# A change to a kernel

A Trainium2 kernel in raw Bass. Each change is traced through the code before it is run; then its result is given, and at the end why.

## The inputs

From the reference program:

~~~python
D_MODEL = 2048
BATCH = 1
SEQ = 256
DEPTH = 1
MIX_WIDTH = D_MODEL
POOL_WIDTH = MIX_WIDTH // 2
POOL_WINDOWS = (2, 4, 8, 16)
POOL_GROUP = POOL_WIDTH // len(POOL_WINDOWS)
ATTN_WIDTH = MIX_WIDTH - POOL_WIDTH
HEAD_DIM = 128
N_HEADS = ATTN_WIDTH // HEAD_DIM
DILATED_PATTERNS = ((128, 1), (512, 4), (2048, 16))
MAX_WINDOW = max(w for w, _ in DILATED_PATTERNS)
Q_BLOCK = 128
IN_WIDTH = POOL_WIDTH + 3 * ATTN_WIDTH
D_FF = 4 * D_MODEL
NORM_EPS = 1e-6
N_BRANCH = 4
BRANCH_WIDTH = 512
EPS = 1e-6
N_MOD = 6
DA_HEADS = 4
DA_QK_DIM = 64
DA_V_DIM = 128
N_BUCKETS = 32
MAX_DISTANCE = 128
ML_HEADS = 4
ML_DIM = 128
ML_CONV = 4
GLA_HEADS = 4
GLA_DK = 64
GLA_DV = 128
GLA_RANK = 16
GLA_TAU = 16.0
CHUNK = 64
S5_CH = 16
S5_GROUPS = BRANCH_WIDTH // S5_CH
S5_STATE = 64
FFN_HIDDEN = -(-(8 * D_MODEL) // (3 * 256)) * 256
DA_QK_W = DA_HEADS * 2 * DA_QK_DIM
DA_V_W = DA_HEADS * DA_V_DIM
ML_W = ML_HEADS * ML_DIM
GLA_K_W = GLA_HEADS * GLA_DK
GLA_V_W = GLA_HEADS * GLA_DV
def setup_inputs(seed=0):
    out = dict(first_inputs(seed))
    for name, value in second_inputs(seed + 1).items():
        if name != "x":
            out[name + "_2"] = value
    return out
def setup_inputs(seed=0):
    import zlib
    import numpy as np
    out = dict(_drawn_inputs(seed))
    spreads = {}
    factors = {'ada_b_2': 3.315,
     'norm_g_2': 7.569,
     'gla_ba_2': 6.012,
     's5_a_re_2': 64.0,
     's5_a_im_2': 64.0,
     's5_log_dt_2': 64.0,
     's5_b_re_2': 64.0,
     's5_b_im_2': 64.0,
     's5_c_re_2': 64.0,
     's5_c_im_2': 64.0,
     's5_glu_b_2': 64.0,
     'b_gate_2': 36.443,
     'rel_bias_2': 7.784}
    for name, (base, spread) in spreads.items():
        noise = np.random.default_rng([zlib.crc32(name.encode()), seed]).standard_normal(out[name].shape)
        drawn = base * np.exp(spread * noise) if base else spread * noise
        out[name] = __import__('jax').numpy.asarray(drawn.astype(out[name].dtype))
    for name, factor in factors.items():
        out[name] = (out[name] * factor).astype(out[name].dtype)
    return out
~~~

## The kernel

This version passes the check below. Parts that the changes do not touch are left out, as marked.

~~~python
from contextlib import ExitStack
import numpy as np
import concourse.bass as bass
from concourse import mybir
F32 = mybir.dt.float32
F32R = mybir.dt.float32r
ALU = mybir.AluOpType
ACT = mybir.ActivationFunctionType
AX_X = mybir.AxisListType.X
P = 128
S = 256
D = 2048
KT = D // P
# ... lines 14 to 16 left out
UK = 2
COLS = 512
FT = COLS // P
RAW = 4
LEAD = 4
UA = KT // UK
UB = FT // UK
D_FF = 4 * D
FFN = 5632
# ... lines 26 to 32 stand in the diff
UG = UA // 2
OUT_ORDER = [(c, UG * half + q) for c, half in OUT_GROUPS for q in ((2, 3, 0, 1) if (c, half) == (0, 0) else range(UG))]
OUT_LAST = [UG * OUT_GROUPS.index((c, 1)) + UG - 1 for c in range(4)]
R_END_H = H_FFN + 3 * FFN_SUPER
POOL_WINDOWS = (2, 4, 8, 16)
POOL_PAD = max(POOL_WINDOWS)
# ... lines 39 to 46 stand in the diff
    POOL_BUFS[_g] = [(_next + i) % 2 for i in range(POOL_WINDOWS[_g].bit_length() - 1)]
    _next = 1 - POOL_BUFS[_g][-1]
POOL_END = {50: 2, 53: 3, 57: 0, 58: 1}
SCORES_AT = (25, 28, 31, 34, 41, 44, 47, 50)
# ... lines 51 to 55 left out
LAM_INIT = 0.8 - 0.6 * float(np.exp(-0.3 * 0))
# ... lines 57 to 75 left out
ADA_RING = 4
# ... lines 77 to 97 left out
WIDE_K, WIDE_COLS = 2 * UK, COLS // 2
IN2_SLOT = {}
_slot = 0
# ... lines 101 to 127 left out
X_PIECES = ((0, 2), (2, 4), (4, 8), (8, 16))
# ... lines 129 to 143 left out
def s5_in_blocks(inputs):
    blocks = np.zeros((S5_TILES, 8, S5_CH, 2, 4, 2, S5_STATE), np.float32)
    for part, n in enumerate(("s5_b_re_2", "s5_b_im_2")):
        b = np.reshape(inputs[n], (S5_TILES, 4, 2, S5_STATE, S5_CH))
# ... lines 148 to 150 left out
    return blocks.reshape(S5_TILES, P, 2 * 4 * P)
def small_columns(inputs):
    w = np.reshape(inputs["w_in_2"], (SMALL_UNITS, SMALL_K, P, -1)).transpose(0, 2, 1, 3)
    o = np.zeros((SMALL_UNITS, P, SMALL_K, P), np.float32)
    for at, col, n in ((0, COL_GATES, BR_HEADS), (32, COL_GATES + BR_HEADS, BR_HEADS), (64, COL_GLA_A, GLA_RANK)):
        o[:, :, :, at:at + n] = w[:, :, :, col:col + n]
    return o
def wide_columns(inputs):
# ... lines 159 to 164 stand in the diff
    p = np.arange(P)[:, None]
    for qt, (at, keys) in enumerate(((0, P), (P, S))):
        d = qt * P + p - np.arange(keys)[None, :]
        n = np.zeros(d.shape)
# ... lines 169 to 171 left out
        c["dist"][:, at:at + keys] = np.where(n > 0, -d, NEG)
    j, t = np.arange(P)[:, None], np.arange(P)[None, :]
    for i, level in enumerate(GLA_LEVELS):
        c["levels"][:, i * P:(i + 1) * P] = ((t // level) % 2 == 1) & (j // level == t // level - 1)
    c["causal"][:] = np.where(j >= t, 0.0, NEG)
    for g, w in enumerate(POOL_WINDOWS):
        c["poolfix"][:, g * POOL_PAD:(g + 1) * POOL_PAD] = w / np.minimum(np.arange(POOL_PAD) + 1, w)
# ... lines 179 to 185 left out
    large = exact + (np.log(np.maximum(n, 1) / exact) / np.log(MAX_DISTANCE / exact) * (N_BUCKETS - exact)).astype(int)
    bucket = np.where(n < exact, n, np.minimum(large, N_BUCKETS - 1))
# ... lines 188 to 192 left out
    return np.concatenate([c[n] for n in CONST], axis=1)
SEMS = """first_in first_hi const_in gain_turned gain_ready vec_in tokens_in small_in x_turned cs_ready lam_sums exps_ready
bias_psum bias_copied bias_in hi_ready lo_ready unit_done drained0 drained1 sq_ready sq_summed sum_ready
var_ready std_ready hop_hi hop_ready tok_sums tok_var tok_guess half_done inv_psum xT_ready gain_rows wide_in mix_read
pool_w_in pool_summed pooled pool_psum pool_ready a_scores a_masked a_negmax a_exp a_probs a_probsT_psum a_probsT
a_out_psum a_out hid_sq hid_turned hid_hi hid_ready ada_used mod_summed mod_ready gates_ready d_scores
d_masked d_negmax d_exp d_probs d_probsT_psum d_probsT d_out_psum d_out branch_ready hn_sq hn_sum
hn_var hn_std m_conv m_silu m_absz m_log m_rows m_bc m_BT m_qk m_A m_E m_S m_ST_psum m_ST m_out_psum
# ... lines 201 to 208 stand in the diff
    sem = {n: ctx.enter_context(nc.semaphore(n)) for n in SEMS}
    x_in = [ctx.enter_context(nc.semaphore(f"x_in{i}")) for i in range(4)]
    raw_landed = [ctx.enter_context(nc.semaphore(f"raw_landed{i}")) for i in range(RAW)]
    ada_landed = [ctx.enter_context(nc.semaphore(f"ada_landed{i}")) for i in range(ADA_RING)]
    drained = [sem["drained0"], sem["drained1"]]
# ... lines 214 to 216 left out
    hop = sb("hop_part", [P, KT, 2, S], F32R)
    hop_hi, hop_lo = hop[:, :, 0], hop[:, :, 1]
    hid_hi = sb("hid_hi_part", [P, 2, FT, S], F32R)
    hid_lo = sb("hid_lo_part", [P, 2, FT, S], F32R)
    w_raw = sb("w_raw", [P, RAW, UK, COLS])
    w_hi = sb("w_hi", [P, LEAD, UK, COLS], F32R)
    w_lo = sb("w_lo", [P, LEAD, UK, COLS], F32R)
# ... lines 224 to 257 left out
    SETS = [(PS[0], PS[1]), (PS[2], PS[3])]
# ... lines 259 to 264 left out
    def T(t, n=None):
        return arena[:, t, :] if n is None else arena[:, t:t + n, :]
    def flat(ap):
        return ap.rearrange("p a b -> p (a b)")
# ... lines 269 to 318 left out
    SUM_X, SUM_MLP, SUM_MID, SUM_Y, SUM_MIX, SUM_FFN, SUM_POOL, SUM_HEADS = range(8)
    SUM_BRANCH = {1: SUM_POOL, 2: SUM_HEADS}
    def inverse(i, t):
        return tok_inv[:, TT * i + t:TT * i + t + 1]
    def units(w):
        return w.rearrange("(q k p) n -> q p k n", p=P, k=UK)
    w_in, w_out, w_up, w_down = (units(a[n][0]) for n in ("w_in", "w_out", "w_up", "w_down"))
# ... lines 326 to 335 left out
    def _(sp):
        def load_x(i):
            k0, k1 = X_PIECES[i]
            sp.dma_start(T(XT + k0, k1 - k0), x_by_dim[:, k0:k1]).then_inc(x_in[i], 16)
# ... lines 340 to 342 left out
        def load(R, j, src, cond=True):
            if cond:
                sp.wait_ge(sem["lo_ready"], R * 8 + (j - RAW + 1))
            sp.dma_start(w_raw[:, j % RAW], src).then_inc(raw_landed[j % RAW], 16)
        def load_gate_rows(g):
            sp.wait_ge(sem["gate_bias"], g + 1)
            sp.dma_start(gate_raw, a["b_gate_2"][0][g // 4, part(g % 4)].partition_broadcast(P)).then_inc(sem["gate_rows_in"], 16)
# ... lines 350 to 361 left out
        sp.dma_start(vecs[:, 0:KT], columns[:, 0:KT]).then_inc(sem["vec_in"], 16)
        first = slice(IN_ORDER[0] * COLS, (IN_ORDER[0] + 1) * COLS)
        sp.dma_start(w_raw[:, 0, 0], w_in[0, :, 0, first]).then_inc(sem["first_in"], 16)
        sp.dma_start(w_raw[:, 0, 1], w_in[0, :, 1, first]).then_inc(raw_landed[0], 16)
        load_x(1)
        for q in range(1, RAW):
            load(0, q, w_in[q, :, :, first], cond=False)
            if q < 3:
                load_x(q + 1)
        sp.dma_start(vecs[:, KT:], columns[:, KT:]).then_inc(sem["tokens_in"], 16)
        for g in range(2):
            for j in range(4 * UA):
                if g == 0 and j < RAW:
# ... lines 375 to 381 stand in the diff
                    sp.dma_start(const[:], consts).then_inc(sem["const_in"], 16)
        for j in range(4 * UA):
            ada(ADA_OUT, j, G_OUT, ada_cols(G_OUT))
            c, q = OUT_ORDER[j]
            load(R_OUT, j, w_out[q, :, :, c * COLS:(c + 1) * COLS])
        for q in range(UA):
            load(R_MLP, q, w_up[q, :, :, 0:COLS])
# ... lines 389 to 409 left out
        def load_small(q):
            sp.wait_ge(sem["lo_ready"], in2_before(3, q))
            for k in range(0, SMALL_K, UK):
                sp.dma_start(small(w_raw, q)[:, k:k + UK], small_in[q, :, k:k + UK]).then_inc(raw_landed[q], 16)
        for c, q in IN2_UNITS:
# ... lines 415 to 419 left out
            else:
                col = in2_col(c)
                if (c, q) >= (4, 0):
                    sp.wait_ge(sem["lo_ready"], in2_before(c, q))
# ... lines 424 to 468 left out
    def _(pe):
        def mm(o, w, r, start=True, stop=True):
            return nc.tensor.matmul(o, w, r, start=start, stop=stop, skip_group_check=True)
        def unit(R, j, s, hi, lo, k0, first, last, ftiles=FT):
            pe.wait_ge(sem["lo_ready"], R * 8 + (j + 1))
            slot = j % LEAD
# ... lines 475 to 481 left out
            m.then_inc(sem["unit_done"], 1)
        def early_unit(j, s, last):
            def place(f):
                return SETS[s][f // 2][:, (f % 2) * S:(f % 2 + 1) * S], slice(f * P, (f + 1) * P)
            slot = j % LEAD
# ... lines 487 to 494 left out
            pe.wait_ge(sem["hi_ready"], R_IN * 8 + (j + 1))
            for k in range(1 if j == 0 else 0, UK):
                high(k)
            pe.wait_ge(sem["lo_ready"], R_IN * 8 + (j + 1))
# ... lines 499 to 502 left out
            m.then_inc(sem["unit_done"], 1)
        def token_unit(R, j, s, hi, lo, k0, first, last):
            pe.wait_ge(sem["lo_ready"], R * 8 + (j + 1))
            slot = j % LEAD
# ... lines 507 to 512 left out
            m.then_inc(sem["unit_done"], 1)
        def token_half(j, s, t, hi, lo, k0, first, last, keep=0):
            o, rows = SETS[s][t][:], slice(t * P, (t + 1) * P)
            wh, wl = (held(b, j) for b in (hid_hi, hid_lo)) if j < keep else (b[:, j % LEAD] for b in (w_hi, w_lo))
# ... lines 517 to 521 left out
        def chunk(R, j0, H, s, hi=hop_hi, lo=hop_lo, nu=UA, ftiles=FT, ready=None, between=None):
# ... lines 523 to 529 left out
        def token_chunk(R, j0, H, s, hi=hop_hi, lo=hop_lo, nu=UA, ready=None, between=None):
            pe.wait_ge(drained[s], H + 1)
            for q in range(nu):
                if ready:
                    ready(q)
                token_unit(R, j0 + q, s, hi, lo, UK * q, q == 0, q == nu - 1)
                if between:
                    between(j0 + q)
        def wide_chunk(c, between):
            for q in range(UA):
                i, k0 = IN2_SLOT[c] + q // (UA // 2), WIDE_K * q % KT
                if q % (UA // 2) == 0:
                    pe.wait_ge(drained[i % 2], H_IN2 + i // 2 + 1)
                pe.wait_ge(sem["lo_ready"], in2_done(c, q))
                wh, wl = (flat(w[:, q % LEAD]).rearrange("p (k n) -> p k n", k=WIDE_K) for w in (w_hi, w_lo))
                tiles = [(SETS[i % 2][f], k, slice(f * P, (f + 1) * P)) for f in range(2) for k in range(WIDE_K)]
                for o, k, cols in tiles:
                    mm(o[:], wh[:, k, cols], flat(hop[:, k0 + k]), start=k0 + k == 0, stop=False)
                for o, k, cols in tiles:
# ... lines 549 to 554 stand in the diff
                pe.wait_ge(sem["var_ready"], n - 1)
            for t in range(TT):
                m = mm(PS[4][:, t:t + 1], T(BRANCH_SQ[n])[:, t * P:(t + 1) * P], ones[:, 0:1])
            m.then_inc(sem["sum_ready"], 1)
        def normed(n):
            return lambda q: pe.wait_ge(sem["hop_ready"], HOP[n] + UK * (q + 1))
# ... lines 561 to 574 left out
        def scores(o, q, k):
            mm(o[:, 0:P], q[:, 0:P], k[:, 0:P])
            return mm(o[:, P:CW], q[:, P:S], k[:, 0:S])
# ... lines 578 to 581 left out
        def weighted_values(o, v, pt):
            mm(o[:, 0:S], v[:, 0:P], pt[:, 0:S], stop=False)
            return mm(o[:, P:S], v[:, P:S], pt[:, S:CW], start=False)
        def turn_pair(o, src):
# ... lines 586 to 592 stand in the diff
            for g, bank in zip(groups, banks):
                pe.wait_ge(sem["pooled"], POOL_ORDER.index(g) + 1)
                for f in range(2):
                    for c in range(2):
                        m = mm(PS[bank][:, f * S:(f + 1) * S], pool_w[:, 2 * g + c, f * P:(f + 1) * P], T(2 * g + c),
                               start=c == 0 and f == 0, stop=c == 1)
                m.then_inc(sem["pool_psum"], 1)
        def first_mixer(u):
            if u == 14:
                pe.wait_ge(sem["inverse_ready"], 1)
                for t in range(TT):
                    m = mm(PS[4][:, t * P:(t + 1) * P], ones[:], span(46, t * P, P))
                m.then_inc(sem["inv_psum"], 1)
            if u == 17:
                pe.wait_ge(drained[0], H_IN + 2)
                pe.wait_ge(sem["const_in"], 16)
                pe.wait_ge(sem["small_in"], 16 * N_SMALL)
                mm(PS[4][0:BR_HEADS, 0:384], bias_table, C("rowsel", n=384)[BROWS, :]).then_inc(sem["bias_psum"], 1)
# ... lines 611 to 635 left out
                pool_product(POOL_ORDER[2:4], (6, 7))
        pe.wait_ge(drained[0], H_IN + 1)
        for q in range(UA):
            normed(0)(q)
# ... lines 640 to 646 stand in the diff
                if i == 0:
                    stored(7)
                for h in range(2):
                    g = 2 * i + h
# ... lines 651 to 654 left out
            for c in range(3):
                if u == OUT_LAST[c] + (3 if c == 0 else 2):
                    i = OUT_GROUPS.index((c, 1))
# ... lines 658 to 671 left out
        def down(R, j0, H, s0, par, ready, between=None):
# ... lines 673 to 676 left out
        def last_rows(q):
            if q == 3:
                pe.wait_ge(drained[1], H_MLP + 1)
# ... lines 680 to 687 left out
        token_chunk(R_MLP, 0, H_MLP, 0, ready=last_rows)
        with pe.Fori(0, MLP_SUPER // 2 - 1) as i:
            R, H = R_MLP + 1 + 4 * i, H_MLP + 5 * i
# ... lines 691 to 694 left out
        R, H = R_MLP + 29, H_MLP + 35
        token_chunk(R, 0, H, 1)
        down(R, 8, H + 1, 0, 0, MLP_SUPER - 1, between=turn_at(11, MLP_SUPER - 1))
        def turn_half(n, t, src):
            pe.wait_ge(sem["rows_ready"], ROW_SETS[n] + t + 1)
# ... lines 700 to 706 left out
        def turn_rest(n, c, src):
            pe.wait_ge(sem["rows_ready"], ROW_SETS[n] + c + 1)
            pe.wait_ge(sem["xT_ready"], KEPT[n] + STAGGER + 2 * (c - 1))
            turn_chunk(n, c, src, ((4, 5), (6, 7))[c % 2])
        def staggered_chunk(n, R, H, src, between=None):
            pe.wait_ge(drained[0], H + 1)
            for t in range(TT):
                for q in range(STAGGER):
                    if t == 0:
                        if q == 3:
                            turn_half(n, 1, src)
                        pe.wait_ge(sem["lo_ready"], R * 8 + (q + 1))
# ... lines 719 to 722 left out
                    if t == 1:
                        m.then_inc(sem["unit_done"], 1)
            for q in range(STAGGER, UA):
                pe.wait_ge(sem["hop_ready"], HOP[n] + UK * (q + 1))
# ... lines 727 to 730 left out
        def tiled_down(R, j0, H, hi, lo, before_last=None):
            for t in range(TT):
                for q in range(STAGGER):
                    n, k = 2 + q // UB, q % UB
                    if t == 0:
                        if k == 0:
                            pe.wait_ge(drained[n % 2], H + 1)
                        pe.wait_ge(sem["lo_ready"], R * 8 + (j0 + q + 1))
# ... lines 739 to 741 left out
                    if t == 1:
                        m.then_inc(sem["unit_done"], 1)
# ... lines 744 to 756 left out
        pe.wait_ge(drained[1], H_IN2 + IN2_SLOT[3] // 2 + 1)
        for q in range(SMALL_UNITS):
            pe.wait_ge(sem["lo_ready"], in2_done(3, q))
# ... lines 760 to 765 left out
            m.then_inc(sem["unit_done"], 2)
        def attention_steps(h):
            def steps(u):
                q = u % UA
                if q == 0:
                    for c in range(2):
                        pe.wait_ge(drained[c], H_IN2 + 4 - c)
# ... lines 773 to 847 left out
        def gla_steps(u):
            if u % 4 == 2 and u // 4 < GLA_STEPS:
# ... lines 850 to 855 left out
                q0, k0 = (28, 30) if level == 0 else (44, 46)
# ... lines 857 to 908 left out
        def s5_steps(g):
            for t in range(S5_TILES):
                slot = S5_SLOT[t]
# ... lines 912 to 939 left out
                pe.wait_ge(sem["merged_kept"], n)
# ... lines 941 to 945 left out
            m.then_inc(sem["merged_turned"], 1)
        for i in range(4):
            R, H = R_GATE + 5 * i, H_GATE + 4 * i
# ... lines 949 to 952 left out
                pe.wait_ge(sem["gate_bias"], g + 2)
# ... lines 954 to 968 left out
        for q in range(UA - STAGGER, UA):
            pe.wait_ge(sem["lo_ready"], R_OUT2 * 8 + (3 * UA + q + 1))
            m = token_half(3 * UA + q, 1, 0, hop_hi, hop_lo, UK * q, False, q == UA - 1)
        m.then_inc(sem["half_done"], 1)
        for q in range(UA - STAGGER, UA):
            m = token_half(3 * UA + q, 1, 1, hop_hi, hop_lo, UK * q, False, q == UA - 1)
            m.then_inc(sem["unit_done"], 1)
# ... lines 976 to 979 left out
        def ffn_step(R, H, at, par, m, between=None):
# ... lines 981 to 987 left out
        R, H = R_FFN + 2 + 6 * PAIRS, H_FFN + 1 + 6 * PAIRS
# ... lines 989 to 1003 left out
    def _(act):
        def copy(o, i, scale=1.0):
            return nc.scalar.activation(o, i, ACT.Copy, scale=scale)
        def split(R, j, first=False, cols=COLS):
            act.wait_ge(raw_landed[j % RAW], (R * (8 // RAW) + j // RAW) * 16 + 16)
            if not first:
                act.wait_ge(sem["unit_done"], R * 8 + (j - LEAD + 1))
            copy(w_hi[:, j % LEAD, :, 0:cols], w_raw[:, j % RAW, :, 0:cols]).then_inc(sem["hi_ready"], 1)
# ... lines 1012 to 1014 left out
        def halves(ap):
            return ap.rearrange("p (a b) -> p a b", a=2)
# ... lines 1017 to 1022 left out
        def branch_hi(first, n, name):
            for k in range(first, first + n):
                copy(hop_hi[:, k], T(k), scale=vec(name, k % BRANCH_TILES)).then_inc(sem["hop_hi"], 1)
# ... lines 1026 to 1048 left out
        def then(ins):
            chained[0] += 1
            ins.then_inc(sem["act_chain"], 1)
            act.wait_ge(sem["act_chain"], chained[0])
        def inverse_root(o, v):
            return nc.scalar.activation(o, v, ACT.Abs_reciprocal_sqrt)
        def hi_pair(n, b):
            act.wait_ge(sem["xT_ready"], TURNED[n] + b // 2 + 1)
            copy(hop_hi[:, 2 * b:2 * b + 2], T(XT + 2 * b, 2)).then_inc(sem["hop_hi"], 2)
        DT, MAG, THR, SIN, HALF = 0, 1, 2, 3, 4
        act.wait_ge(sem["cleared"], 1)
        copy(tok_guess[:, 0:1], ones[:, 0:1])
        act.wait_ge(sem["vec_in"], 16)
        for b in range(KT // 2):
# ... lines 1063 to 1067 left out
            m.then_inc(sem["hop_hi"], 2)
            if b == 0:
                act.wait_ge(sem["first_in"], 16)
                copy(w_hi[:, 0, 0], w_raw[:, 0, 0]).then_inc(sem["first_hi"], 1)
                act.wait_ge(raw_landed[0], 16)
                act.wait_ge(sem["first_hi"], 1)
                copy(w_hi[:, 0, 1], w_raw[:, 0, 1]).then_inc(sem["hi_ready"], 1)
            else:
                split(R_IN, b, first=b < LEAD)
        def first_mixer(u):
# ... lines 1078 to 1114 left out
            for i, first in enumerate((0, 2)):
                if u == (57, 59)[i]:
                    for g, bank in zip(POOL_ORDER[first:first + 2], ((4, 5), (6, 7))[i]):
                        act.wait_ge(sem["pool_psum"], POOL_ORDER.index(g) + 1)
# ... lines 1119 to 1122 left out
            if u == 60:
                act.wait_ge(sem["pool_ready"], 4)
                branch_hi(4, 4, "pool_out_norm_g")
                branch_hi(0, 4, "pool_out_norm_g")
# ... lines 1127 to 1135 stand in the diff
            if j == 0:
                act.wait_ge(sem["a_out"], HEADS // 2)
                branch_hi(8, 4, "attn_out_norm_g")
                squares(2, 0, 8)
            if j in (2, 3):
                act.wait_ge(sem["a_out_psum"], HEADS // 2 + j - 1)
                copy(T(8 + 2 * j, 2), halves(PS[(7, 5)[j - 2]][:])).then_inc(sem["a_out"], 1)
# ... lines 1143 to 1158 left out
            if 0 <= b < 6:
                act.wait_ge(sem["unit_done"], R_OUT * 8 + 3 * UA + b + 1)
# ... lines 1161 to 1184 left out
        for j in range(UA):
            split(R_MLP, j + LEAD)
            if j == 0:
                act.wait_ge(drained[1], H_MLP + 1)
# ... lines 1189 to 1195 left out
        act.wait_ge(sem["inverse_ready"], 2)
# ... lines 1197 to 1213 left out
        def both_squares():
            act.wait_ge(drained[0], H_IN2)
            act.wait_ge(sem["s_spilled"], 16 * S5_TILES)
            token_square(SUM_MID, 0, x_tok, 16)
            act.wait_ge(sem["half_gained"], 1)
            return token_square(SUM_Y, 0, Y_TOK, 20)
        def half_square(n, t, spare):
            k = 2 * t + n - 2
            cols = part(n)
            act.wait_ge(sem["half_added"], k + 1)
            nc.scalar.activation(span(spare, 0, COLS), x_tok[:, t, cols], ACT.Square, accum_out=sums[:, SUM_MID, t, n:n + 1])
            act.wait_ge(sem["half_gained"], 2 + k + 1)
# ... lines 1226 to 1231 left out
        def hi_half(n, t, b):
            cols = slice(t * P, (t + 1) * P)
            act.wait_ge(sem["xT_ready"], KEPT[n] + STAGGER * t + b + 1)
            copy(hop_hi[:, 2 * b:2 * b + 2, cols], T(XT + 2 * b, 2)[:, :, cols]).then_inc(sem["hop_hi"], 1)
# ... lines 1236 to 1243 left out
        def hi_rest(n, b):
            act.wait_ge(sem["xT_ready"], KEPT[n] + 2 * STAGGER + b - 4 + 1)
            copy(hop_hi[:, 2 * b:2 * b + 2], T(XT + 2 * b, 2)).then_inc(sem["hop_hi"], 2)
# ... lines 1247 to 1266 left out
        act.wait_ge(drained[1], H_IN2)
        token_square(SUM_MID, 1, x_tok, 24)
        held_split(R_IN2, 0)
        act.wait_ge(sem["half_gained"], 2)
# ... lines 1271 to 1290 left out
        def projection_unit(c, q):
            ahead = in2_ahead(c, q)
            slot = ahead[1] % LEAD
            at = UA * ahead[0] + ahead[1] + (UA - LEAD if ahead[0] == 3 else 0)
            act.wait_ge(raw_landed[slot], (R_IN2 * (8 // RAW) + at // RAW) * 16 + 16)
            act.wait_ge(sem["unit_done"], in2_before(*ahead))
# ... lines 1297 to 1300 left out
        def wide_lo(c, q):
            if c not in WIDE or q % (UA // 2) != UA // 2 - 1:
                return
            half_chunk = q // (UA // 2)
            act.wait_ge(sem["unit_done"], in2_done(c, q))
            for f in range(2):
                m = copy(T(IN2_TILE[c] + 2 * half_chunk + f), SETS[(IN2_SLOT[c] + half_chunk) % 2][f][:, S:2 * S])
            m.then_inc(sem["wide_lo"], 1)
# ... lines 1309 to 1360 left out
            act.wait_ge(sem["gate_rows_in"], 16 * (g + 1))
            for t in range(TT):
                m = copy(SETS[0][t][:], gate_raw)
            m.then_inc(sem["gate_bias"], 1)
# ... lines 1365 to 1441 left out
        def s5_steps(g):
            for t in range(1, S5_TILES):
                slot = S5_SLOT[t - 1]
# ... lines 1445 to 1489 left out
                    act.wait_ge(sem["merged_turned"], n + 1)
# ... lines 1491 to 1493 left out
                    m.then_inc(sem["merged_kept"], 1)
                b = j - 31
                if i == 3 and 0 <= b < 6:
                    act.wait_ge(sem["unit_done"], (R_GATE + 15) * 8 + 30 + b + 1)
                    act.wait_ge(sem["merged_kept"], b // 2 + 1)
# ... lines 1499 to 1509 left out
                act.wait_ge(sem["merged_turned"], 4)
# ... lines 1511 to 1529 left out
        act.wait_ge(sem["unit_done"], R_FFN * 8)
# ... lines 1531 to 1593 left out
            act.wait_ge(sem["half_added"], 4 + 2 * t + n - 2 + 1)
# ... lines 1595 to 1601 left out
    def _(dve):
        V = nc.vector
        steps = [0]
        def then(ins):
            steps[0] += 1
            ins.then_inc(sem["dve_chain"], 1)
            dve.wait_ge(sem["dve_chain"], steps[0])
        def stt(o, i0, scalar, i1, op0, op1, **k):
            return V.scalar_tensor_tensor(o, i0, scalar, i1, op0, op1, **k)
        def split(R, j, cols=COLS):
            dve.wait_ge(sem["hi_ready"], R * 8 + (j + 1))
            V.tensor_tensor(w_lo[:, j % LEAD, :, 0:cols], w_raw[:, j % RAW, :, 0:cols],
                            w_hi[:, j % LEAD, :, 0:cols].bitcast(F32), ALU.subtract).then_inc(sem["lo_ready"], 1)
        def held_split(R, j):
            dve.wait_ge(sem["hi_ready"], R * 8 + (j + 1))
            V.tensor_tensor(held(hid_lo, j), w_raw[:, j % RAW], held(hid_hi, j).bitcast(F32), ALU.subtract).then_inc(sem["lo_ready"], 1)
        def halves(ap):
            return ap.rearrange("p (a b) -> p a b", a=2)
        def add_tokens(R, j, s, at, c):
            dve.wait_ge(sem["unit_done"], R * 8 + (j + 1))
# ... lines 1622 to 1628 left out
        def token_variance(k, i, sig, count):
# ... lines 1630 to 1632 left out
            V.tensor_scalar(v, v, 1.0 / D, EPS, ALU.mult, ALU.add).then_inc(sem["tok_var"], 1)
# ... lines 1634 to 1637 left out
        def branch_lo(first, n, name):
            for k in range(first, first + n):
                i = HOP[1] + (k + BRANCH_TILES // 2) % BRANCH_TILES if k < BRANCH_TILES else HOP[2] + k - BRANCH_TILES
                dve.wait_ge(sem["hop_hi"], i + 1)
# ... lines 1642 to 1650 left out
        def add_branch(i):
            c, half = OUT_GROUPS[i]
            dve.wait_ge(sem["unit_done"], R_OUT * 8 + UG * (i + 1))
# ... lines 1654 to 1657 left out
        def lo_pair(n, b):
            dve.wait_ge(sem["hop_hi"], HOP[n] + 2 * (b + 1))
# ... lines 1660 to 1664 left out
        V.memset(bias_all[:], 1.0).then_inc(sem["dve_chain"], 1)
        steps[0] += 1
        dve.wait_ge(sem["dve_chain"], 1)
        dve.sem_inc(drained[0], 1)
        dve.sem_inc(drained[1], 1)
        dve.sem_inc(sem["cleared"], 1)
        def by_token(ap, tiles):
            return ap.unsqueeze(1).to_broadcast([P, tiles, S])
        for b in range(KT // 2):
            dve.wait_ge(sem["hop_hi"], 2 * (b + 1))
# ... lines 1675 to 1678 left out
        def lambda_sums():
            dve.wait_ge(sem["small_in"], 16 * N_SMALL)
# ... lines 1681 to 1687 left out
        def ada(slots, j, g):
            for i, u in enumerate(slots):
                if u == j:
                    k = i % KT
                    slot = k % ADA_RING
                    acc = span(ADA_ACC, 0, ADA_COLS)
                    w = span(ADA_SLOTS, slot * ADA_COLS, ADA_COLS)
                    dve.wait_ge(ada_landed[slot], ((g + i // KT) * (KT // ADA_RING) + (k // ADA_RING + 1)) * 16)
# ... lines 1696 to 1724 left out
        def first_mixer(u):
# ... lines 1726 to 1748 left out
        def pool_end(g):
            dve.wait_ge(sem["pool_summed"], POOL_ORDER.index(g) + 1)
            u, total = T(2 * g, 2), pool_bufs[POOL_BUFS[g][-1]]
            scale = C("poolfix", lo=g * POOL_PAD, n=POOL_PAD).unsqueeze(1).to_broadcast([P, 2, POOL_PAD])
# ... lines 1753 to 1768 stand in the diff
            return s5v[:, i]
        def s5_angle():
            dve.wait_ge(sem["exps_ready"], 1)
            then(V.tensor_tensor(v(MAG), v(DT), are, ALU.mult))
            then(V.tensor_tensor(v(THR), v(DT), aim, ALU.mult))
            then(V.tensor_scalar(v(K), v(THR), float(1 / (2 * np.pi)), ROUND, ALU.mult, ALU.add))
# ... lines 1775 to 1820 left out
        inv0 = T(45)
        for j in range(8 * UA):
            if j == 14:
                dve.wait_ge(sem["inv_psum"], 1)
                then(V.tensor_copy(inv0, PS[4][:, 0:S]))
# ... lines 1826 to 1835 stand in the diff
                dve.sem_inc(sem["s_pow"], 1)
            if j == 11:
                token_variance(1, SUM_X, sem["tok_sums"], 1)
            if j == 12:
                token_inverse(1, SUM_X)
                dve.wait_ge(sem["const_in"], 16)
                for t in range(TT):
                    m = V.tensor_scalar(span(46, t * P, P), ident, inverse(SUM_X, t), None, ALU.mult)
                m.then_inc(sem["inverse_ready"], 1)
# ... lines 1845 to 1889 left out
        for j in range(UA):
# ... lines 1891 to 1896 left out
            if j == 5:
                token_inverse(2, SUM_MLP)
                dve.sem_inc(sem["inverse_ready"], 1)
        def turn_blocks(m):
            dve.wait_ge(sem["hid_sq"], m + 1)
            V.transpose(flat(T(HID_B, FT)), flat(T(0, FT))).then_inc(sem["hid_turned"], 1)
# ... lines 1903 to 1906 left out
        with dve.Fori(0, MLP_SUPER // 2 - 1) as i:
            R, H = R_MLP + 1 + 4 * i, H_MLP + 5 * i
# ... lines 1909 to 1939 left out
        def lo_half(n, t, b):
            cols = slice(t * P, (t + 1) * P)
            dve.wait_ge(sem["hop_hi"], HOP[n] + STAGGER * t + b + 1)
            V.tensor_tensor(hop_lo[:, 2 * b:2 * b + 2, cols], T(XT + 2 * b, 2)[:, :, cols],
                            hop_hi[:, 2 * b:2 * b + 2, cols].bitcast(F32), ALU.subtract).then_inc(sem["hop_ready"], 1)
        def gained(t, n):
            return V.tensor_tensor(Y_TOK[:, t, part(n)], x_tok[:, t, part(n)], wide[:, part(n)], ALU.mult)
        for j in range(3 * UA - LEAD):
# ... lines 1948 to 1958 left out
            if j in (17, 19):
                n = j // 19
                dve.wait_ge(drained[n], H_IN2)
                for t in range(TT):
                    m = gained(t, n)
                m.then_inc(sem["half_gained"], 1)
        def last_part(n, t):
# ... lines 1966 to 1968 left out
            else:
                dve.wait_ge(sem["unit_done"], (R_MLP + 29) * 8 + 20 + UB * (n - 1))
            V.tensor_tensor(x_tok[:, t, part(n)], SETS[n % 2][t][:], x_tok[:, t, part(n)], ALU.add).then_inc(sem["half_added"], 1)
            dve.wait_ge(sem["half_added"], k + 1)
            gained(t, n).then_inc(sem["half_gained"], 1)
            if t == 1:
                dve.sem_inc(drained[n % 2], 1)
# ... lines 1976 to 1994 left out
        mid_scaled(0, half(0)).then_inc(sem["rows_ready"], 1)
# ... lines 1996 to 2006 left out
        mid_scaled(1, half(0)).then_inc(sem["rows_ready"], 1)
# ... lines 2008 to 2013 left out
        mid_scaled(1, part(2)).then_inc(sem["rows_ready"], 1)
# ... lines 2015 to 2018 left out
        mid_scaled(1, part(3)).then_inc(sem["rows_ready"], 1)
        def projection_unit(c, q):
            ahead = in2_ahead(c, q)
            slot = ahead[1] % LEAD
# ... lines 2023 to 2025 left out
                                ALU.subtract).then_inc(sem["lo_ready"], 2)
            else:
                V.tensor_tensor(w_lo[:, slot], w_raw[:, slot], w_hi[:, slot].bitcast(F32), ALU.subtract).then_inc(sem["lo_ready"], 1)
        def wide_store(c, q):
            if c not in WIDE or q % (UA // 2) != UA // 2 - 1:
                return
            half_chunk = q // (UA // 2)
            s = (IN2_SLOT[c] + half_chunk) % 2
            dve.wait_ge(sem["wide_lo"], 2 * WIDE.index(c) + half_chunk + 1)
# ... lines 2035 to 2157 left out
                    dve.sem_inc(sem["gate_bias"], 1)
# ... lines 2159 to 2304 left out
        for i in range(4):
            R, H = R_GATE + 5 * i, H_GATE + 4 * i
# ... lines 2307 to 2319 left out
                    dve.wait_ge(sem["unit_done"], R * 8 + (j + 1))
# ... lines 2321 to 2388 left out
        scaled(0, half(0)).then_inc(sem["rows_ready"], 1)
# ... lines 2390 to 2403 left out
        row_variance(NEXT_COL[1], SUM_X, 1, 2).then_inc(sem["tok_var"], 1)
        row_inverse(8, NEXT_COL[1])
        scaled(1, half(0)).then_inc(sem["rows_ready"], 1)
# ... lines 2407 to 2411 left out
        scaled(1, part(2)).then_inc(sem["rows_ready"], 1)
# ... lines 2413 to 2416 left out
        scaled(1, part(3)).then_inc(sem["rows_ready"], 1)
# ... lines 2418 to 2438 left out
        dve.wait_ge(sem["cleared"], 2)
        dve.wait_ge(sem["unit_done"], R_FFN * 8 + 2 * UA)
        product(H_FFN)
        PAIRS = FFN_SUPER // 2 - 1
        with dve.Fori(0, PAIRS) as i:
            R, H = R_FFN + 2 + 6 * i, H_FFN + 1 + 6 * i
            for j in range(48):
# ... lines 2446 to 2452 left out
                if j % 24 == 15:
                    dve.wait_ge(sem["unit_done"], R * 8 + (j + 1))
# ... lines 2455 to 2457 left out
        for j in range(48):
# ... lines 2459 to 2465 left out
            if j % 24 == 15:
                dve.wait_ge(sem["unit_done"], R * 8 + (j + 1))
# ... lines 2468 to 2494 left out
        def final_part(n, t):
# ... lines 2496 to 2498 left out
            else:
                dve.wait_ge(sem["unit_done"], R * 8 + LEAD + UB * (n - 1))
            V.tensor_tensor(ACC_TOK[:, t, part(n)], SETS[n % 2][t][:], ACC_TOK[:, t, part(n)], ALU.add).then_inc(sem["half_added"], 1)
            dve.wait_ge(sem["half_added"], 4 + k + 1)
# ... lines 2503 to 2506 left out
        cols = [TT * SUM_FFN + t for t in range(TT)]
# ... lines 2508 to 2525 left out
    def _(pool):
        G = nc.gpsimd
        steps = [0]
        def then(ins):
            steps[0] += 1
            ins.then_inc(sem["pool_chain"], 1)
            pool.wait_ge(sem["pool_chain"], steps[0])
        def small(o, i):
            pool.dma_start(o, i).then_inc(sem["small_in"], 16)
        pool.wait_ge(sem["cleared"], 1)
        pool.wait_ge(sem["lo_ready"], 12)
# ... lines 2537 to 2542 left out
        for o in s5c:
            small(flat(o[:]), s5_in[:, at:at + 256])
            at += 256
        small(s5v[:, 15, :], s5_in[:, at:at + 16])
        pool.wait_ge(sem["bias_copied"], 1)
        pool.dma_start(bias_row_scratch[:], span(32, 0, 384)[0:BR_HEADS, :]).then_inc(sem["scratch_out"], 16)
        pool.wait_ge(sem["scratch_out"], 16)
        pool.dma_start(T(32, 8), a["pool_w"][0].rearrange("g (c p) f -> p (g c) f", p=P)).then_inc(sem["pool_w_in"], 16)
        pad = POOL_PAD
        for b in pool_bufs:
# ... lines 2553 to 2560 stand in the diff
            m = G.tensor_tensor(sums_of[0][:, :, pad + 1:], u[:, :, 1:], u[:, :, 0:S - 1], ALU.add)
            for n, (src, dst) in enumerate(zip(sums_of, sums_of[1:])):
                lag = 2 << n
                then(m)
                if n == 0 and POOL_ORDER.index(g) > 0:
                    pool.wait_ge(sem["pooled"], POOL_ORDER.index(g))
                m = G.tensor_tensor(dst[:, :, pad:], src[:, :, pad:], src[:, :, pad - lag:pad + S - lag], ALU.add)
            m.then_inc(sem["pool_summed"], 1)
            h = POOL_ORDER.index(g)
            pool.dma_start(bias_scratch[h], bass.AP(bias_row_scratch, h * 384, [[0, P], [1, 384]])).then_inc(sem["scratch_out"], 16)
            pool.wait_ge(sem["pool_summed"], POOL_ORDER.index(g) + 1)
# ... lines 2572 to 2597 left out
        for t in range(S5_TILES):
# ... lines 2599 to 2612 left out
            pool.dma_start(s5_scratch[t], flat(T(16, 12))).then_inc(sem["s_spilled"], 16)
        pool.wait_ge(sem["hop_ready"], HOP[7])
        pool.wait_ge(sem["x_normed"], 4)
        pool.wait_ge(sem["scratch_out"], 80)
# ... lines 2617 to 2621 left out
        def gain_out(i):
            pool.wait_ge(sem["gain_rows"], i + 1)
            pool.dma_start(gain_scratch[i].rearrange("(k p) -> k p", p=P),
                           gain_rows[32 + 32 * i:32 + 32 * i + KT, :]).then_inc(sem["scratch_out"], 16)
            pool.wait_ge(sem["scratch_out"], 16 * i + 96)
        gain_out(0)
        pool.wait_ge(sem["mod_ready"], G_IN2 + 1)
        for i in range(2):
            for j in (IN2_SLOT[4 + i], IN2_SLOT[4 + i] + 1):
                pool.wait_ge(drained[j % 2], H_IN2 + j // 2 + 2)
# ... lines 2632 to 2641 left out
        pool.sem_inc(sem["m_conv"], 1)
        pool.wait_ge(sem["x_normed"], 4)
        pool.dma_start(x_scratch[:], x[:]).then_inc(sem["x_parked"], 16)
        def tables_back(t):
            pool.dma_start(T((58, 16)[t % 2], 8), s5_scratch[t, :, 0:8 * S].rearrange("p (k n) -> p k n", k=8)
                           ).then_inc(s_in[t % 2], 16)
            pool.dma_start(T(S5_B[t % 2], 4), s5_blocks[t].rearrange("p (k n) -> p k n", k=4)).then_inc(s_in[t % 2], 16)
# ... lines 2649 to 2669 left out
        G.memset(T(0, KT), 0.0).then_inc(sem["cleared"], 1)
# ... lines 2671 to 2676 left out
ffn_w_in_2 ffn_w_out_2""".split()
def kernel(**inputs):
# ... lines 2679 to 2682 left out
    for name in INPUTS:
        v = np.ascontiguousarray(inputs[name])
        arrays[f"in_{name}"] = v
        aps[name] = nc.dram_tensor(f"in_{name}", v.shape, mybir.dt.from_np(v.dtype), kind="ExternalInput").ap()
    arrays["in_constants"] = shape_constants()
    consts = nc.dram_tensor("in_constants", arrays["in_constants"].shape, F32, kind="ExternalInput").ap()
    by_dim = np.ascontiguousarray(arrays["in_x"].reshape(S, KT, P).transpose(2, 1, 0))
# ... lines 2690 to 2700 stand in the diff
~~~

## The check

Each version is built for the chip and then run in the instruction-level simulator with its race detector on. The run must end, and the outputs must be finite and agree with the reference within bounds. A version can fail by a data race, a semaphore race, a deadlock, NaN or inf, wrong values, a read of memory that it has not written, or a refusal by the build. The simulator fills memory that was never written with NaN and refuses most reads of bytes that still belong to an earlier tile.

## Change 1, to the kernel above

~~~diff
--- before.py
+++ after.py
@@ -26,7 +26,7 @@
 MLP_SUPER = D_FF // COLS
 FFN_SUPER = FFN // COLS
 R_IN, R_OUT, R_MLP, R_IN2, R_GATE, R_OUT2, R_FFN = 0, 8, 12, 44, 56, 76, 80
-H_IN, H_OUT, H_MLP, H_IN2, H_GATE, H_OUT2, H_FFN = 0, 4, 8, 48, 58, 74, 76
+H_IN, H_OUT, H_MLP, H_IN2, H_GATE, H_OUT2, H_FFN = 0, 7, 11, 51, 61, 77, 79
 def out_evicted(i):
     return H_OUT + i // 2 + 2
 OUT_GROUPS = [(0, 0), (1, 0), (0, 1), (1, 1), (2, 0), (2, 1), (3, 0), (3, 1)]
@@ -39,8 +39,17 @@
 HEADS = 8
 DILATED_PATTERNS = ((128, 1), (512, 4), (2048, 16))
 A_SCALE = float(P) ** -0.5
-IN_ORDER = (2, 4, 6, 3, 5, 1, 0, 7)
+IN_ORDER = (2, 6, 4, 3, 5, 1, 0, 7)
 POOL_ORDER = (2, 3, 0, 1)
+IN_WIDE = (2, 3, 4, 5, 6)
+IN_SLOT = {}
+_slot = 0
+for _p in range(8):
+    IN_SLOT[_p] = _slot
+    _slot += 2 if _p in IN_WIDE else 1
+IN_END = [IN_SLOT[_p] + (1 if _p in IN_WIDE else 0) for _p in range(8)]
+def in_drained(slot):
+    return H_IN + slot // 2 + 2
 POOL_BUFS = {}
 _next = 1
 for _g in POOL_ORDER:
@@ -159,6 +168,11 @@
     w = np.reshape(inputs["w_in_2"], (D, -1))
     cols = [w[:, in2_col(c):in2_col(c) + COLS].reshape(UA // 2, WIDE_K, P, 2, WIDE_COLS).transpose(3, 0, 2, 1, 4) for c in WIDE]
     return np.stack(cols).reshape(len(WIDE), UA, P, UK, COLS)
+def wide_first_columns(inputs):
+    w = np.reshape(inputs["w_in"], (D, -1))
+    cols = [w[:, IN_ORDER[p] * COLS:(IN_ORDER[p] + 1) * COLS].reshape(UA // 2, WIDE_K, P, 2, WIDE_COLS).transpose(3, 0, 2, 1, 4)
+            for p in IN_WIDE]
+    return np.stack(cols).reshape(len(IN_WIDE), UA, P, UK, COLS)
 def shape_constants():
     c = {n: np.zeros((P, w), np.float32) for n, (_, w) in CONST.items()}
     c["ident"][:] = np.eye(P)
@@ -201,8 +215,8 @@
 m_out m_sig g_z_psum g_z g_absz g_log g_arg g_exp g_qk g_att_psum g_att_read g_att g_x_copied
 g_out_psum g_out g_sig s_trig s_sin s_pow s_spilled s_in0 s_in1 s_c0 s_c1 s_bu_psum s_bu s_first s_x
 s_y_psum s_y s_z s_glu_psum s_glu glu_in x_normed x_parked x_back op_hi sig_free merged_hi merged_ready res_ready stored
-wide_lo gate_rows_in gate_bias merged_turned merged_kept half_added half_gained act_chain dve_chain pool_chain scratch_out rows_ready inverse_ready cleared""".split()
-def two_blocks(nc, a, consts, columns, x_by_dim, s5_in, s5_blocks, small_in, wide_in2, out):
+wide_lo gate_rows_in gate_bias in_lo merged_turned merged_kept half_added half_gained act_chain dve_chain pool_chain scratch_out rows_ready inverse_ready cleared""".split()
+def two_blocks(nc, a, consts, columns, x_by_dim, s5_in, s5_blocks, small_in, wide_in1, wide_in2, out):
     ctx = ExitStack()
     def sb(name, shape, dt=F32):
         return ctx.enter_context(nc.sbuf_tensor(name, shape, dt))
@@ -375,7 +389,8 @@
                     continue
                 ada(ADA_FIRST, 4 * UA * g + j, G_IN, ada_cols(G_IN))
                 c = IN_ORDER[4 * g + j // UA]
-                load(R_IN + 4 * g, j, w_in[j % UA, :, :, c * COLS:(c + 1) * COLS])
+                p = 4 * g + j // UA
+                load(R_IN + 4 * g, j, wide_in1[IN_WIDE.index(p), j % UA] if p in IN_WIDE else w_in[j % UA, :, :, c * COLS:(c + 1) * COLS])
                 if g == 0 and 5 <= j < 9:
                     load_tokens(j - 5)
                 if (g, j) == (0, 9):
@@ -549,6 +564,20 @@
                     m = mm(o[:, 0:S], wl[:, k, cols], hop_hi[:, k0 + k], start=False, stop=k0 + k == KT - 1)
                 m.then_inc(sem["unit_done"], 1)
                 between(UA * c + q)
+        def wide_first(p, between):
+            for q in range(UA):
+                i, k0 = IN_SLOT[p] + q // (UA // 2), WIDE_K * q % KT
+                if q % (UA // 2) == 0:
+                    pe.wait_ge(drained[i % 2], in_drained(i) - 1)
+                pe.wait_ge(sem["lo_ready"], R_IN * 8 + UA * p + q + 1)
+                wh, wl = (flat(w[:, q % LEAD]).rearrange("p (k n) -> p k n", k=WIDE_K) for w in (w_hi, w_lo))
+                for f in range(2):
+                    o, cols = SETS[i % 2][f], slice(f * P, (f + 1) * P)
+                    for k in range(WIDE_K):
+                        mm(o[:], wh[:, k, cols], flat(hop[:, k0 + k]), start=k0 + k == 0, stop=False)
+                        m = mm(o[:, 0:S], wl[:, k, cols], hop_hi[:, k0 + k], start=False, stop=k0 + k == KT - 1)
+                m.then_inc(sem["unit_done"], 1)
+                between(UA * p + q)
         def branch_sum(n):
             pe.wait_ge(sem["sq_summed"], n)
             if n > 1:
@@ -586,7 +615,7 @@
             nc.tensor.transpose(o[:, 0:P], src[:, 0:P], ident)
             return nc.tensor.transpose(o[:, P:S], src[:, P:S], ident)
         def stored(p):
-            pe.wait_ge(drained[p % 2], H_IN + p // 2 + 2)
+            pe.wait_ge(drained[IN_END[p] % 2], in_drained(IN_END[p]))
         def pool_product(groups, banks):
             pool_w = T(32, 8)
             pe.wait_ge(sem["pool_w_in"], 16)
@@ -640,7 +669,10 @@
             early_unit(q, 0, q == UA - 1)
             first_mixer(q)
         for p in range(1, 8):
-            (token_chunk if IN_ORDER[p] >= 6 else chunk)(R_IN, UA * p, H_IN + p // 2, p % 2, between=first_mixer)
+            if p in IN_WIDE:
+                wide_first(p, first_mixer)
+            else:
+                token_chunk(R_IN, UA * p, H_IN + IN_SLOT[p] // 2, IN_SLOT[p] % 2, between=first_mixer)
         def last_heads(u):
             if u in (2, 3):
                 i = u - 2
@@ -1127,9 +1159,19 @@
             if u == 62:
                 for g in range(2):
                     squares(1, g, 0)
+        def first_lo(j):
+            p, q = j // UA, j % UA
+            if p not in IN_WIDE or q % (UA // 2) != UA // 2 - 1:
+                return
+            half_chunk = q // (UA // 2)
+            act.wait_ge(sem["unit_done"], R_IN * 8 + j + 1)
+            for f in range(2):
+                m = copy(T(4 * IN_ORDER[p] + 2 * half_chunk + f), SETS[(IN_SLOT[p] + half_chunk) % 2][f][:, S:2 * S])
+            m.then_inc(sem["in_lo"], 1)
         for j in range(8 * UA):
             if j >= LEAD:
                 split(R_IN, j + LEAD)
+            first_lo(j)
             first_mixer(j)
         for j in range(4 * UA):
             split(R_OUT, j + LEAD)
@@ -1753,16 +1795,25 @@
             then(V.tensor_tensor(total[:, :, POOL_PAD:2 * POOL_PAD], total[:, :, POOL_PAD:2 * POOL_PAD], scale, ALU.mult))
             stt(u, total[:, :, POOL_PAD:], 1.0 / POOL_WINDOWS[g], u, ALU.mult, ALU.subtract).then_inc(sem["pooled"], 1)
         def scaled_chunk(p):
+            s = IN_SLOT[p] % 2
             dve.wait_ge(sem["unit_done"], R_IN * 8 + UA * (p + 1))
             if IN_ORDER[p] >= 6:
                 for t in range(TT):
                     m = V.tensor_scalar(T(4 * IN_ORDER[p], 4)[:, :, t * P:(t + 1) * P],
-                                        SETS[p % 2][t][:].rearrange("p (h d) -> p h d", h=4), inverse(SUM_X, t), None, ALU.mult)
-                m.then_inc(drained[p % 2], 1)
+                                        SETS[s][t][:].rearrange("p (h d) -> p h d", h=4), inverse(SUM_X, t), None, ALU.mult)
+                m.then_inc(drained[s], 1)
                 return
             for b in range(2):
-                m = V.tensor_tensor(T(4 * IN_ORDER[p] + 2 * b, 2), halves(SETS[p % 2][b][:]), by_token(inv0, 2), ALU.mult)
-            m.then_inc(drained[p % 2], 1)
+                m = V.tensor_tensor(T(4 * IN_ORDER[p] + 2 * b, 2), halves(SETS[s][b][:]), by_token(inv0, 2), ALU.mult)
+            m.then_inc(drained[s], 1)
+        def scaled_half(p, half_chunk):
+            s = (IN_SLOT[p] + half_chunk) % 2
+            o = T(4 * IN_ORDER[p] + 2 * half_chunk, 2)
+            dve.wait_ge(sem["in_lo"], 2 * IN_WIDE.index(p) + half_chunk + 1)
+            for f in range(2):
+                m = V.tensor_tensor(o[:, f], SETS[s][f][:, 0:S], o[:, f], ALU.add)
+            then(m)
+            V.tensor_tensor(o, o, by_token(inv0, 2), ALU.mult).then_inc(drained[s], 1)
         DT, MAG, THR, SIN, HALF, COS, RE, IM, DEN, FRE, FIM, T0, T1, K = range(14)
         are, aim = vec("s5_a_re_2", 0, 16), vec("s5_a_im_2", 0, 16)
         def v(i):
@@ -1826,10 +1877,13 @@
                 scaled_chunk(0)
             if j == 63:
                 scaled_chunk(7)
+                dve.sem_inc(drained[1], 1)
             if j >= LEAD:
                 split(R_IN, j + LEAD)
-            if j % UA == UA - 1 and 0 < j // UA < 7:
-                scaled_chunk(j // UA)
+            if j // UA in IN_WIDE and j % (UA // 2) == UA // 2 - 1:
+                scaled_half(j // UA, j % UA // (UA // 2))
+            if j == 2 * UA - 1:
+                scaled_chunk(1)
             if j in coefficients:
                 coefficients[j]()
             if j == 40:
@@ -2553,8 +2607,8 @@
             then(G.memset(b, 0.0))
         for g in POOL_ORDER:
             w = POOL_WINDOWS[g]
-            p = IN_ORDER.index(g // 2)
-            pool.wait_ge(drained[p % 2], H_IN + p // 2 + 2)
+            slot = IN_SLOT[IN_ORDER.index(g // 2)] + g % 2
+            pool.wait_ge(drained[slot % 2], in_drained(slot))
             u = T(2 * g, 2)
             sums_of = [pool_bufs[i] for i in POOL_BUFS[g]]
             G.tensor_copy(sums_of[0][:, :, pad:pad + 1], u[:, :, 0:1])
@@ -2690,11 +2744,11 @@
     laid_out = {}
     for name, v in (("in_columns", vector_columns(inputs)), ("in_x_by_dim", by_dim), ("in_s5", s5_columns(inputs)),
                     ("in_s5_blocks", s5_in_blocks(inputs)), ("in_small_columns", small_columns(inputs)),
-                    ("in_wide_columns", wide_columns(inputs))):
+                    ("in_wide_first", wide_first_columns(inputs)), ("in_wide_columns", wide_columns(inputs))):
         arrays[name] = np.ascontiguousarray(v)
         laid_out[name] = nc.dram_tensor(name, v.shape, F32, kind="ExternalInput").ap()
     out = nc.dram_tensor("out_0", (1, S, D), F32, kind="ExternalOutput").ap()
     two_blocks(nc, aps, consts, laid_out["in_columns"], laid_out["in_x_by_dim"], laid_out["in_s5"],
-               laid_out["in_s5_blocks"], laid_out["in_small_columns"], laid_out["in_wide_columns"], out)
+               laid_out["in_s5_blocks"], laid_out["in_small_columns"], laid_out["in_wide_first"], laid_out["in_wide_columns"], out)
     r = run_bass_kernel_spmd(nc, [arrays], core_ids=[0])
     return r.results[0]["out_0"]
~~~

### Trace

1. Hunks in order.
 - H_OUT to H_FFN each grow by 3.
 - `IN_ORDER` swaps positions 1 and 2. New: `IN_WIDE`, `IN_SLOT`, `IN_END`, `in_drained`.
 - `wide_first_columns` is new host data.
 - Semaphore `in_lo` and argument `wide_in1` are new.
 - The SP loads take wide units for p in 2..6.
 - `wide_first` is new on PE, using banks PS[0..3].
 - `stored` and the chunk loop are re-indexed.
 - ACT gets `first_lo`, which writes arena tiles.
 - DVE gets `scaled_half`, new set choices and one `sem_inc(drained[1])`.
 - The Pool wait is re-indexed.
 - The host passes the new tensor.

2. Slot table. The loop gives `IN_SLOT` = 0,1,2,4,6,8,10,12 and `IN_END` = 0,1,3,5,7,9,11,12, so there are 13 slots. Each `drained` starts at 1. Draining slot i brings `drained[i%2]` to i//2+2, which is `in_drained(i)`. Set 0 drains slots 0,2,..,12, seven times, ending at 8. Set 1 drains 1,3,..,11, six times, plus the added `dve.sem_inc(drained[1], 1)`, also ending at 8. The output phase waits H_OUT+1 = 8. Old H_OUT was 4 for four drains each, so +3 is right, and every later H constant moves by the same 3.

3. Could the bare `sem_inc` fire before slot 11's drain? It follows `scaled_chunk(7)`, which waits `unit_done` >= 64. Unit 63 needed its `lo_ready`, attached to a DVE split issued after slot 11's last multiply (j=55). DVE is strict FIFO, so slot 11's increment is already in. Closed by that wait.

4. Host layout. Per chunk the array is (4, 4, P, 2, 256), transposed with (3,0,2,1,4) to (2,4,P,4,256) and reshaped to (8,P,2,512). Unit q holds half q//4 and k tiles 4*(q%4)..+3. `wide_first` uses `k0 = WIDE_K*q % KT` = 0,4,8,12,0,4,8,12 and views the slot as k=4 by n=256. The column base `IN_ORDER[p]*COLS` matches the destination `4*IN_ORDER[p]`. The load source is [P,2,512], the shape of `w_raw[:, j%RAW]`. With UA=8, q%LEAD equals the global unit index mod 4.

5. The matmul. `mm(o[:], wh, flat(hop[:, k]))` writes 512 fp32 columns, one bank: high product in 0:S, the low-activation product in S:2S. The start flag is set only at k=0 and clears the bank before anything accumulates; the wl product then adds into 0:S. Does interleaving the two change a flag? At k=0, q%4==0, the whole-bank write comes first and the small one has start=False, so its bits are set and it adds. The last instruction carries `unit_done`, and matmuls complete in order. The hop tiles were all awaited by `normed(0)(q)` for q=0..7 in chunk 0.

6. PE against the drains.
 - p=1 (columns 6) is a token chunk on set 1 and waits `drained[1]` >= 1.
 - Slot 2 at u=16 waits `drained[0]` >= 2, from `scaled_chunk(0)` at DVE j=14. DVE reaches j=14 after splits through unit 17, and PE u=14 supplies `inv_psum` without slot 2. No cycle.
 - Slot 3 at u=20 waits `drained[1]` >= 2, from `scaled_chunk(1)` at j=15.
 - Slot 4 at u=24 waits `drained[0]` >= 3, from the half at j=19.
 - Middle: slot 8 at u=40 waits `drained[0]` >= 5, slot 6, half at j=35.
 - Last: slot 12 at u=56 waits `drained[0]` >= 7, slot 10, j=51.
 The drain is always at least five units behind the waiting unit after the start.

7. ACT and DVE around a half. ACT waits `unit_done` >= j+1, the same value its split(j+4) waits. It copies S:2S of both banks into tiles f=0,1 and increments `in_lo` on the second; ACT is FIFO. DVE waits `2*index+half+1`: p=2 gives 1,2, p=6 gives 9,10; ACT produces ten in that order. DVE then reads 0:S of the same banks, after ACT's reads, so there is no bank collision. `then(m)` waits on the second add before the multiply reads both tiles. Each add has one PSUM operand and one SBUF operand, legal. PE meanwhile writes the other set, and returns only after the drain attached to the multiply.

8. DVE coverage. p=0 at j=14, p=1 at j=15, halves for p=2..6 at q=3 and q=7, p=7 at j=63. All once. The token branch needs `inverse(SUM_X, t)`; `token_inverse(1, SUM_X)` runs at j=12. `inv0` at T(45) is written at j=14 and lies outside T(0..31).

9. Suspicion: the order swap puts the first key chunk at p=2, while the calls of `stored` inside the left-out part of PE `first_mixer` are unedited. If one there names 1, is the key read protected? The first scores run at u=25, inside p=3. Slot 4's own wait at u=24 asks `drained[0]` >= 3, so slot 2 (T(16), T(17)) is written. Slot 5's wait at u=28 asks `drained[1]` >= 3, so slot 3 (T(18), T(19)) is written before the scores at 31 and 34. Queries from p=0 and values from p=1 are older. For 41 and 44, slot 8 (u=40) covers slot 6; slot 9 (u=44) covers slot 7 before 47 and 50. The order holds whichever literal is there, if heads take tiles in order.

10. Pool reads. g=2 gives p=5, slot 8, tiles T(4,2), which is half 0 of columns 1. g=3 gives slot 9, T(6,2). g=0 gives slot 10, g=1 slot 11. Each `in_drained(slot)` is reached by that half's multiply; the last is at j=55, before `pool_end(1)` at 58. The extra `drained[1]` count comes only at j=63, behind `pool_end(1)`, so it cannot meet Pool's wait for 7 early.

11. Phase boundary. p=7 now sits in set 0, and the output phase begins by waiting `drained[0]` >= 8. DVE gives it at j=63 after `unit_done` 64 without needing an output unit. `stored(7)` waits the same 8. This only delays PE.

12. Earlier writes into the arena. p=1 now writes T(24..27) at j=15 rather than j=23. Token data may lie there earlier; its placement is left out. Its sums were finished by `token_variance(1, SUM_X, sem["tok_sums"], 1)` at j=11 on the same DVE queue, so squares reading those tokens precede. ACT's `first_lo` writes begin at j=19, later than that. Other left-out tenants of T(24..27) between j=15 and j=23 cannot be checked.

13. Mixer waits: ACT or DVE at step j may wait for PE work a few units on, and PE at a slot start needs a drain of about five units back. Splits allow PE at most about four units ahead, so that drain has been issued. No cycle in the printed lines. `in_lo` is one more semaphore in the name list.

14. Forecast: no fault found in the printed lines. The riskiest new access is the key read after the swap, closed by `pe.wait_ge(drained[i % 2], in_drained(i) - 1)` at slots 4 and 5. The residual risk is an unseen user of T(24..27). The version is expected to pass.

Verdict before the run: it passes the check (chance of passing: 84 in 100).

### Result

The version passed the check. It also gave the right result on a Trainium2 chip.

## Why change 1 passed

A near version failed with a semaphore race:

~~~text
SemaphoreRace: Pool (I-17701) waits for semaphore $119 drained1 >= 7, which can be met by DVE (I-14406) (incremented it to 7) and also by DVE (I-14407) (incremented it to 8): on hardware the wait may pass after either.
~~~

From that version to this one:

~~~diff
--- before.py
+++ after.py
@@ -1878,10 +1878,9 @@
             if j == 63:
                 scaled_chunk(7)
+                dve.sem_inc(drained[1], 1)
             if j >= LEAD:
                 split(R_IN, j + LEAD)
             if j // UA in IN_WIDE and j % (UA // 2) == UA // 2 - 1:
                 scaled_half(j // UA, j % UA // (UA // 2))
-            if j == UA * IN_WIDE[-1] + UA - 1:
-                dve.sem_inc(drained[1], 1)
             if j == 2 * UA - 1:
                 scaled_chunk(1)
~~~

The most fragile spot is the bare `dve.sem_inc(drained[1], 1)`. Pool, for g=1, waits on slot 11, so `in_drained(11)` gives `drained1 >= 7`. That value must come from the multiply ending `scaled_half(6, 1)` at j=55.

The near version put the bare increment right after that `scaled_half` call in the same j=55 step, with no wait after the multiply. The message names the two increments, to 7 and to 8. The rule, from the PSUM page of the Trainium skill, is that an increment on a sequencer instruction follows dispatch of earlier work, not its completion. It could therefore supply the seventh count before the multiply had written T(2,2). That consequence on a chip was not run.

Here the increment stands at j=63. `POOL_END` places `pool_end(1)` at 58, and its `dve.wait_ge(sem["pool_summed"], POOL_ORDER.index(g) + 1)` needs the fourth sum, which Pool makes only after its wait for 7 has passed. `scaled_chunk(7)` also waits for `unit_done` 64, which needs a DVE split issued after j=55. So only the multiply can meet the wait, and set 1 still reaches the 8 that H_OUT = 7 requires.

The trace in hindsight. The forecast was right. Step 10 decided it: the extra `drained[1]` count comes at j=63, behind `pool_end(1)` at 58, so Pool's wait for 7 cannot take it. Step 3 added that slot 11's own increment is in before the bare one. Steps 9, 12 and 13 rested partly on left-out lines: whether the heads inside PE `first_mixer` take their tiles in order, other users of T(24..27) between j=15 and j=23, and the remaining mixer waits. The passing run settles these doubts for the simulator, and the chip run gave the right result as well.

To carry over. When a bare semaphore increment is added to even out a drain count, list every wait on that semaphore still pending that does not count it, and check that a wait on the incrementing engine ahead of the bare increment, or an explicit drain there, proves, for each, that it has passed or that the increments it counts are in.
